# A change to a kernel

A Trainium2 kernel in Tile. Each change is traced through the code before it is run; then its result is given, and at the end why.

## The inputs

From the reference program:

~~~python
D_MODEL = 1024
BATCH = 1
SEQ = 512
DEPTH = 2
CHUNK = 64
N_META = 16
SB_HEADS = 8
SB_HEAD_DIM = 64
SB_WIDTH = SB_HEADS * SB_HEAD_DIM
CONV_CH = D_MODEL // 2
CONV_K = 31
D_FF = 2816
Q_BLOCK = 128
NORM_EPS = 1e-6
LN_EPS = 1e-5
IN_SIZES = [SB_WIDTH, SB_WIDTH, SB_WIDTH, CONV_CH, CONV_CH, D_MODEL, D_MODEL]
IN_SPLITS = [int(s) for s in np.cumsum(IN_SIZES)[:-1]]
IN_WIDTH = int(sum(IN_SIZES))
kernel_name = "hybrid_stickbreak_conformer_macaron"
_drawn_inputs = setup_inputs
def setup_inputs(seed: int = 0) -> dict:
    key = jax.random.key(seed)
    ks = iter(jax.random.split(key, 32))
    def w(shape, fan_in, scale=1.0):
        return jax.random.normal(next(ks), shape, jnp.float32) * (scale * fan_in ** -0.5)
    def gain(shape):
        return 1.0 + 0.05 * jax.random.normal(next(ks), shape, jnp.float32)
    def bias(shape):
        return 0.02 * jax.random.normal(next(ks), shape, jnp.float32)
    L_ = DEPTH
    return {
        "x": jax.random.normal(next(ks), (BATCH, SEQ, D_MODEL), jnp.float32),
        "meta": jax.random.normal(next(ks), (N_META, D_MODEL), jnp.float32),
        "ffn1_norm": gain((L_, D_MODEL)),
        "ffn1_w_gate": w((L_, D_MODEL, D_FF), D_MODEL),
        "ffn1_w_up": w((L_, D_MODEL, D_FF), D_MODEL),
        "ffn1_w_down": w((L_, D_FF, D_MODEL), D_FF),
        "mix_norm": gain((L_, D_MODEL)),
        "w_in": w((L_, D_MODEL, IN_WIDTH), D_MODEL),
        "w_attn_out": w((L_, SB_WIDTH, D_MODEL), SB_WIDTH),
        "conv_w": w((L_, CONV_K, CONV_CH), CONV_K),
        "conv_b": bias((L_, CONV_CH)),
        "conv_ln_g": gain((L_, CONV_CH)),
        "conv_ln_b": bias((L_, CONV_CH)),
        "w_conv_out": w((L_, CONV_CH, D_MODEL), CONV_CH),
        "w_out": w((L_, D_MODEL, D_MODEL), D_MODEL),
        "ffn2_norm": gain((L_, D_MODEL)),
        "ffn2_w_gate": w((L_, D_MODEL, D_FF), D_MODEL),
        "ffn2_w_up": w((L_, D_MODEL, D_FF), D_MODEL),
        "ffn2_w_down": w((L_, D_FF, D_MODEL), D_FF),
        "final_norm": gain((D_MODEL,)),
    }
def setup_inputs(seed=0):
    import zlib
    import numpy as np
    out = dict(_drawn_inputs(seed))
    spreads = {}
    factors = {'conv_b': 3.641, 'conv_ln_b': 6.856}
    for name, (base, spread) in spreads.items():
        noise = np.random.default_rng([zlib.crc32(name.encode()), seed]).standard_normal(out[name].shape)
        drawn = base * np.exp(spread * noise) if base else spread * noise
        out[name] = __import__('jax').numpy.asarray(drawn.astype(out[name].dtype))
    for name, factor in factors.items():
        out[name] = (out[name] * factor).astype(out[name].dtype)
    return out
~~~

## The kernel

This version passes the check below. Parts that the changes do not touch are left out, as marked.

~~~python
from contextlib import ExitStack, contextmanager
import concourse.bass as bass
import concourse.tile as tile
from concourse import mybir
from concourse._compat import with_exitstack
F32 = mybir.dt.float32
F32R = mybir.dt.float32r
BF16 = mybir.dt.bfloat16
AF = mybir.ActivationFunctionType
ALU = mybir.AluOpType
P = 128
D = 1024
SEQ = 512
META = 16
T = SEQ + META
HALF = T // 2
KD = D // P
DEPTH = 2
DFF = 2816
KF = DFF // P
THIRDS = ((0, 8), (8, 15), (15, 22))
CONV = 512
TAPS = 31
PAD = TAPS - 1
LATE = 1000000
EARLY = 3000
CONV_STEP = 4
GS_FILL = ((0,), (1,), (2,3), (4,5, 6, 7))
NEG = -1e30
N_NORM = 3 * DEPTH * KD + KD
C_CONVB = N_NORM
C_LNG = C_CONVB + DEPTH * 4
C_LNB = C_LNG + DEPTH * 4
C_CONVW = C_LNB + DEPTH * 4
N_PAR = C_CONVW + DEPTH * 4 * TAPS
C_ID = 0
C_TRI = 128
C_MASK = 256
C_L4 = 496
C_MS = 752
N_CONST = 784
@with_exitstack
def kernel_body(ctx, tc, hT, par, const, wg1, wu1, wd1, win, wao, wco, wout, wg2, wu2, wd2, out):
    nc = tc.nc
    act, dve, pool, pe = nc.scalar, nc.vector, nc.gpsimd, nc.tensor
    cst = ctx.enter_context(tc.tile_pool(name="cst", bufs=1))
    hpool = ctx.enter_context(tc.tile_pool(name="hpool", bufs=1))
    upool = ctx.enter_context(tc.tile_pool(name="upool", bufs=1))
    wpool = ctx.enter_context(tc.tile_pool(name="wpool", bufs=1))
    npool = ctx.enter_context(tc.tile_pool(name="npool", bufs=1))
    def f(ap):
        return ap.bitcast(F32)
    def split(x, hi, lo):
        act.copy(hi, x)
        dve.tensor_tensor(out=lo, in0=x, in1=f(hi), op=ALU.subtract)
    @contextmanager
    def priority(offset):
        old = tc.cur_priority
        tc.cur_priority = max(0, old + offset)
        yield
        tc.cur_priority = old
    NOSYNC = mybir.DependencyInfo(mybir.DependencyClass.NoSync, mybir.DependencyReason.DATA)
    SETS = {AF.Ln: "natural_log_exp_and_others", AF.Exp: "natural_log_exp_and_others",
            AF.Silu: "silu_and_others", AF.Sigmoid: "sigmoid_and_others"}
    table = {"set": None, "load": None, "acts": []}
    def fn(out, in_, func, **kw):
        need = SETS[func]
        if table["set"] != need:
            load = act.preload_act_table_set(need)
            for p in table["acts"]:
                tc.add_manual_dep(load.ins, p.ins.name, NOSYNC, reason="table order")
            table.update(set=need, load=load, acts=[])
        i = act.activation(out, in_, func, **kw)
        tc.add_manual_dep(i.ins, table["load"].ins.name, NOSYNC, reason="table order")
        table["acts"].append(i)
    FULL, XO = "full", "x"
    def pv(ps, mode):
        return ps[:, :, :HALF] if mode == FULL else ps[:, 0, :SEQ]
    def sv(t, mode):
        return t[:, :T].rearrange("p (a b) -> p a b", a=2) if mode == FULL else t[:, META:T]
    def ranges(mode):
        return ((0, 0, HALF), (1, HALF, HALF)) if mode == FULL else ((0, META, SEQ),)
    def tri(t, mode):
        return t[:, :T] if mode == FULL else t[:, META:T]
    units = []
    for l in range(DEPTH):
        for fi, (wg, wu, wd) in enumerate(((wg1, wu1, wd1), (wg2, wu2, wd2))):
            if fi == 1:
                for i in range(4):
                    units += [(("b", l, i), win[l, 16 + i], 8), (("a", l, i), win[l, 12 + i], 8)]
                for i in range(4):
                    units += [(("q", l, i), win[l, i], 8), (("k", l, i), win[l, 4 + i], 8), (("v", l, i), win[l, 8 + i], 8)]
                    if i:
                        units += [(("gs", l, j), win[l, 20 + j], 8) for j in GS_FILL[i - 1]]
                units += [(("gs", l, j), win[l, 20 + j], 8) for j in GS_FILL[3]]
                units += [(("ao", l, jj), wao[l, jj], 8) for jj in range(4)]
                units += [(("gc", l, j), win[l, 28 + j], 8) for j in range(8)]
                units += [(("co", l, jj), wco[l, jj], 8) for jj in range(4)]
                units += [(("wo", l, j), wout[l, j], 8) for j in range(8)]
            gu = []
            for m in range(KF):
                gu.append([((f"g{fi}", l, m), wg[l, m], 8), ((f"u{fi}", l, m), wu[l, m], 8)])
            for ti, (m0, m1) in enumerate(THIRDS):
                for m in range(m0 + (1 if ti else 0), m1):
                    units += gu[m]
                if ti < 2:
                    units += gu[m1]
                units += [((f"d{fi}", l, ti, j), wd[l, j, :, m0:m1], m1 - m0) for j in range(8)]
    LOOK = 3
    state = {"prep": 0, "use": 0}
    ready = {}
    def prep_unit():
        key, src, nk = units[state["prep"]]
        state["prep"] += 1
        raw = wpool.tile([P, 8, P], F32, tag="wr", bufs=3, name="wr")
        hi = wpool.tile([P, 8, P], F32R, tag="wh", bufs=4, name="wh")
        lo = wpool.tile([P, 8, P], F32R, tag="wl", bufs=4, name="wl")
        for a, b in ((0, 2), (2, nk)) if state["prep"] == 1 else ((0, nk),):
            nc.sync.dma_start(raw[:, a:b], src[:, a:b])
            split(raw[:, a:b], hi[:, a:b], lo[:, a:b])
        ready[key] = (hi, lo)
    def unit(*key):
        while state["prep"] < min(len(units), state["use"] + 1 + LOOK):
            prep_unit()
        assert units[state["use"]][0] == key, (units[state["use"]][0], key)
        state["use"] += 1
        return ready.pop(key)
    def gemm(ps, w, k0, nk, xs, mode):
        hi, lo = w
        for k in range(nk):
            xh, xl = xs[k]
            for pi, (wt, xt) in enumerate(((hi, xh), (hi, xl), (lo, xh))):
                for b, s, n in ranges(mode):
                    pe.matmul(ps[:, b, :n], wt[:, k0 + k, :], xt[:, s:s + n],
                              start=(k == 0 and pi == 0), stop=(k == nk - 1 and pi == 2))
    prm = cst.tile([P, N_PAR], F32, name="prm")
    nc.sync.dma_start(prm, par)
    h = [hpool.tile([P, T], F32, name=f"h{k}") for k in range(KD)]
    for k in range(KD):
        nc.sync.dma_start(h[k], hT[:, k])
        if k in (0, 3):
            prep_unit()
    cc = cst.tile([P, N_CONST], F32, name="cc")
    nc.sync.dma_start(cc, const)
    ident = cc[:, C_ID:C_ID + P]
    ones = cst.tile([P, P], F32, name="ones")
    pool.memset(ones, 1.0)
    onesm = cst.tile([P, P], F32R, name="onesm")
    dve.tensor_scalar(out=onesm, in0=ones, scalar1=-1.0, scalar2=None, op0=ALU.mult)
    trir = cst.tile([P, P], F32R, name="trir")
    dve.tensor_copy(trir, cc[:, C_TRI:C_TRI + P])
    identb = cst.tile([P, P], BF16, name="identb")
    dve.tensor_copy(identb, ident)
    maskb = cst.tile([P, 240], BF16, name="maskb")
    dve.tensor_copy(maskb, cc[:, C_MASK:C_MASK + 240])
    masksb = cst.tile([64, 32], BF16, name="masksb")
    dve.tensor_copy(masksb, cc[:64, C_MS:C_MS + 32])
    l4 = cc[:64, C_L4:C_L4 + 2 * P]
    bias = cst.tile([P, 4], F32, name="bias")
# ... lines 160 to 163 left out
    B_ONE, B_ZERO = bias[:, 2:3], bias[:, 3:4]
    def col(c):
        return prm[:, c:c + 1]
    def prepare(tp, k, ncol, st, mode=FULL):
        hk = tri(h[k], mode)
        uh = upool.tile([P, T], F32R, tag=f"uh{k}", bufs=1, name=f"uh{k}")
        ul = upool.tile([P, T], F32R, tag=f"ul{k}", bufs=1, name=f"ul{k}")
        act.activation(tri(uh, mode), hk, AF.Copy, scale=col(ncol + k))
        dve.scalar_tensor_tensor(out=tri(ul, mode), in0=hk, scalar=col(ncol + k), in1=f(tri(uh, mode)),
                                 op0=ALU.mult, op1=ALU.subtract)
        st.setdefault("u", []).append((uh, ul))
        squares(tp, k, st, mode)
    def squares(tp, k, st, mode):
        hk = tri(h[k], mode)
        sq = tp.tile([P, T], F32, tag="nt", bufs=3, name="sq")
        act.activation(tri(sq, mode), hk, AF.Square)
        if k == 0:
            st["sq0"] = sq
        else:
            if k == 1:
                st["sum"] = npool.tile([P, T], F32, tag="nsum", bufs=1, name="nsum")
            a = st["sq0"] if k == 1 else st["sum"]
            eng = dve if k >= KD - 2 else pool
            eng.tensor_tensor(out=tri(st["sum"], mode), in0=tri(a, mode), in1=tri(sq, mode), op=ALU.add)
    def rstd_from(tp, src, ps, n, eps, epscol, mode, dst):
        for b, s, w in ranges(mode):
            pe.matmul(ps[:, b, :w], ones, src[:, s:s + w], start=True, stop=True)
        x, y = (tp.tile([P, T], F32, tag="nt", bufs=3, name="nt") for _ in range(2))
        rsqrt(sv(dst, mode), sv(x, mode), sv(y, mode), pv(ps, mode), n, eps, epscol)
    def rsqrt(r, x, y, ps, n, eps, epscol):
        fn(r, ps, AF.Ln, bias=bias[:, epscol:epscol + 1], scale=1.0 / n)
        fn(r, r, AF.Exp, bias=B_ZERO, scale=-0.5)
        dve.tensor_scalar(out=x, in0=ps, scalar1=1.0 / n, scalar2=eps, op0=ALU.mult, op1=ALU.add)
        dve.tensor_tensor(out=y, in0=r, in1=r, op=ALU.mult)
        dve.scalar_tensor_tensor(out=y, in0=y, scalar=-0.5, in1=x, op0=ALU.mult, op1=ALU.mult)
        dve.scalar_tensor_tensor(out=r, in0=y, scalar=1.5, in1=r, op0=ALU.add, op1=ALU.mult)
    def rms_rstd(tp, st, psp, mode):
        dst = npool.tile([P, T], F32, tag="rstd", bufs=1, name="rstd")
        ps = psp.tile([P, 2, 512], F32, tag="ps", name="ps_n")
        rstd_from(tp, st["sum"], ps, D, 1e-6, 0, mode, dst)
        return dst
    def finish(fp, psp, w, nk, xs):
        W = SEQ // 2
        st, mode, k = fin, XO, KD - 1
        pn = psp.tile([P, 2, 512], F32, tag="ps", name="pn")
        sq = fp.tile([P, SEQ], F32, tag="nt", bufs=3, name="sq")
        rs = []
        for b in range(2):
            c = slice(META + b * W, META + b * W + W)
            o = slice(b * W, b * W + W)
            pd = psp.tile([P, 2, 512], F32, tag="ps", name="pd")
            hi, lo = w
            for kk in range(nk):
                xh, xl = xs[kk]
                for pi, (wt, xt) in enumerate(((hi, xh), (hi, xl), (lo, xh))):
                    pe.matmul(pd[:, 0, :W], wt[:, kk, :], xt[:, c], start=(kk == 0 and pi == 0),
                              stop=(kk == nk - 1 and pi == 2))
            if b == 0:
                for e in range(2):
                    pe.matmul(pn[:, e, :W], ones, st["sum"][:, META + e * W:META + e * W + W], start=True, stop=False)
            hk = h[k][:, c]
            dve.scalar_tensor_tensor(out=hk, in0=pd[:, 0, :W], scalar=0.5, in1=hk, op0=ALU.mult, op1=ALU.add)
            act.activation(sq[:, o], hk, AF.Square)
            act.activation(fin["hg"][:, k, o], hk, AF.Copy, scale=col(3 * DEPTH * KD + k))
            pe.matmul(pn[:, b, :W], ones, sq[:, o], start=False, stop=True)
            r, x, y = (fp.tile([P, W], F32, tag=f"f{n}", bufs=2, name=f"f{n}") for n in "rxy")
            rsqrt(r, x, y, pn[:, b, :W], D, 1e-6, 0)
            rs.append((o, r))
        for o, r in rs:
            for k0, k1, eng, q in ((0, 3, dve, nc.sync), (3, 6, dve, nc.scalar), (6, 8, pool, nc.sync)):
                t = fp.tile([P, k1 - k0, W], F32, tag=f"fo{k0}", bufs=2, name="fo")
                eng.tensor_tensor(out=t, in0=fin["hg"][:, k0:k1, o],
                                  in1=r.unsqueeze(1).to_broadcast([P, k1 - k0, W]), op=ALU.mult)
                q.dma_start(out[k0:k1, :, o].rearrange("k p t -> p k t"), t)
    fin = {}
    def finish_prepare(fp, k):
        if k == 0:
            fin["hg"] = fp.tile([P, KD, SEQ], F32, tag="hg", bufs=1, name="hg")
        act.activation(fin["hg"][:, k, :], tri(h[k], XO), AF.Copy, scale=col(3 * DEPTH * KD + k))
        squares(fp, k, fin, XO)
    def ffn(l, fi, st, mode, after):
        with tc.tile_pool(name=f"ffn{l}{fi}", bufs=1, reuse_waits="tile") as fp, \
                tc.tile_pool(name=f"psf{l}{fi}", bufs=4, space=bass.MemoryType.PSUM, reuse_waits="tile") as psp:
            a_parts = {}
            rstd = {}
            if not st:
                for k in range(KD):
                    prepare(fp, k, 0, st)
            def gate_up(m):
                pg = psp.tile([P, 2, 512], F32, tag="ps", name="pg")
                gemm(pg, unit(f"g{fi}", l, m), 0, KD, st["u"], mode)
                pu = psp.tile([P, 2, 512], F32, tag="ps", name="pu")
                gemm(pu, unit(f"u{fi}", l, m), 0, KD, st["u"], mode)
                if m == 0:
                    rstd["r"] = rms_rstd(fp, st, psp, mode)
                r = sv(rstd["r"], mode)
                g = fp.tile([P, T], F32, tag="g", bufs=3, name="g")
                u = fp.tile([P, T], F32, tag="up", bufs=3, name="up")
                dve.tensor_tensor(out=sv(g, mode), in0=pv(pg, mode), in1=r, op=ALU.mult)
                fn(tri(g, mode), tri(g, mode), AF.Silu)
                dve.tensor_tensor(out=sv(u, mode), in0=pv(pu, mode), in1=r, op=ALU.mult)
                ah = fp.tile([P, T], F32R, tag="ah", bufs=10, name="ah")
                al = fp.tile([P, T], F32R, tag="al", bufs=10, name="al")
                pool.tensor_tensor(out=tri(u, mode), in0=tri(u, mode), in1=tri(g, mode), op=ALU.mult)
                split(tri(u, mode), tri(ah, mode), tri(al, mode))
                a_parts[m] = (ah, al)
            for ti, (m0, m1) in enumerate(THIRDS):
                for m in range(m0 + (1 if ti else 0), m1):
                    gate_up(m)
                if ti < 2:
                    gate_up(m1)
                xs = [a_parts[m] for m in range(m0, m1)]
                for j in range(KD):
                    if after is finish_prepare and ti == 2 and j == KD - 1:
                        finish(fp, psp, unit(f"d{fi}", l, ti, j), m1 - m0, xs)
                        break
                    pd = psp.tile([P, 2, 512], F32, tag="ps", name="pd")
                    gemm(pd, unit(f"d{fi}", l, ti, j), 0, m1 - m0, xs, mode)
                    dve.scalar_tensor_tensor(out=sv(h[j], mode), in0=pv(pd, mode), scalar=0.5, in1=sv(h[j], mode),
                                             op0=ALU.mult, op1=ALU.add)
                    if ti == 2:
                        after(fp, j)
    PIECES = ((3, 272, 256, 0), (2, 256, 272, 112), (1, 128, 400, 112), (0, 16, 512, 128))
    def mixer(l, st, omode, after):
        last = omode == XO
        with ExitStack() as es:
            bp = es.enter_context(tc.tile_pool(name=f"mix{l}", bufs=1, reuse_waits="tile"))
            u = st["u"]
            rs = {}
            halves = {FULL: (slice(0, HALF), slice(HALF, T)), XO: (slice(META, T),)}
            def gemm_b(psp, w, k0, nk, xs, mode):
# ... lines 295 to 298 left out
                else:
                    outs = [(psp.tile([P, 512], F32, tag="ps", name="ps")[:, :s.stop - s.start], s) for s in halves[mode]]
# ... lines 301 to 307 left out
            def times(dst, outs, other, d0=0, taps=CONV_STEP):
                for ps, s in outs:
                    i = dve.tensor_tensor(out=dst[:, d0 + s.start:d0 + s.stop], in0=ps, in1=other[:, s], op=ALU.mult)
                last_evac[0] = i
                conv_some(taps, i)
# ... lines 313 to 315 left out
            def conv_some(n, behind):
                with priority(LATE):
                    while n and todo and todo[0][0] < len(uc):
                        i, k = todo.pop(0)
                        w0 = C_CONVW + (l * 4 + i) * TAPS
                        if k == 0:
                            ylist.append(bp.tile([P, PAD + T], F32, tag="cv", bufs=5, name=f"y{i}"))
# ... lines 323 to 329 left out
                        tc.add_manual_dep(t.ins, behind.ins.name, NOSYNC, reason="convolution in the gaps")
                        n -= 1
            def project(psp, *key, mode=FULL):
                return gemm_b(psp, unit(*key), 0, KD, u, mode)
            with tc.tile_pool(name=f"psm{l}", bufs=3, space=bass.MemoryType.PSUM, reuse_waits="tile") as psp, \
                    tc.tile_pool(name=f"psz{l}", bufs=2, space=bass.MemoryType.PSUM, reuse_waits="tile") as psz:
                def ztile():
                    return psz.tile([P, 2, 512], F32, tag="z", name="z")
                with tc.tile_pool(name=f"glu{l}", bufs=1, reuse_waits="tile") as glu:
                    for i in range(4):
                        outs = project(None, "b", l, i)
                        if i == 0:
                            rs["r"] = npool.tile([P, T], F32, tag="rstd", bufs=1, name="rstd")
                            rstd_from(glu, st["sum"], ztile(), D, 1e-6, 0, FULL, rs["r"])
                        t = glu.tile([P, T], F32, tag="tmp", bufs=3, name="tmp")
                        times(t, outs, rs["r"])
                        fn(t, t, AF.Sigmoid)
                        c = bp.tile([P, PAD + T], F32, tag="cv", bufs=5, name=f"uc{i}")
# ... lines 348 to 352 left out
                def gate_sb(j):
                    g = bp.tile([P, T], F32, tag=f"gs{j}", bufs=1, name=f"gs{j}")
                    times(g, project(psp, "gs", l, j, mode=omode), rs["r"])
                    gates.append(g)
                o_parts = []
                with tc.tile_pool(name=f"att{l}", bufs=1, reuse_waits="tile") as ap_:
                    def qkv(i):
                        ts = []
                        for nm, s, mode in (("q", 0.125, omode), ("k", 1.0, FULL), ("v", 1.0, FULL)):
                            t = ap_.tile([P, T], F32, tag="qkv", bufs=4, name=nm + "f")
                            for ps, c in project(psp, nm, l, i, mode=mode):
                                ev = dve.scalar_tensor_tensor(out=t[:, c], in0=ps, scalar=s, in1=rs["r"][:, c],
                                                              op0=ALU.mult, op1=ALU.mult)
                            conv_some(CONV_STEP, ev)
                            ts.append(t)
                        return ts
                    def softplus(dst, z, np_):
                        act.activation(dst, z, AF.Abs)
                        fn(dst, dst, AF.Exp, bias=bias[:np_, 3:4], scale=-1.0)
                        fn(dst, dst, AF.Ln, bias=bias[:np_, 2:3], scale=1.0)
                        dve.scalar_tensor_tensor(out=dst, in0=z, scalar=0.0, in1=dst, op0=ALU.max, op1=ALU.add)
                    def attend(i, qf, kf, vf):
                        QS, KH, KL = [], [], []
                        qc = META if last else 0
                        for hh in range(2):
                            r = slice(64 * hh, 64 * hh + 64)
                            o = slice(64 - 64 * hh, 128 - 64 * hh)
                            qs = ap_.tile([P, T], F32R, tag=f"qs{hh}", bufs=1, name="qs")
                            kh = ap_.tile([P, SEQ], F32R, tag=f"kh{hh}", bufs=1, name="kh")
                            kl = ap_.tile([P, SEQ], F32R, tag=f"kl{hh}", bufs=1, name="kl")
# ... lines 383 to 393 left out
                        kz = ap_.tile([P, 2, P], F32, tag="kz", bufs=1, name="kz")
# ... lines 395 to 404 left out
                        e4 = ap_.tile([64, 32], F32, tag="e4", bufs=2, name="e4")
                        a4 = ap_.tile([64, 32], F32, tag="a4", bufs=2, name="a4")
# ... lines 407 to 410 left out
                        corner = ap_.tile([P, 2, 16], F32, tag="corner", bufs=2, name="corner")
                        zc = zs[96:128, 0:64].rearrange("p (a b) -> p a b", a=2)[:, :, :16]
                        dve.tensor_copy(corner[96:128], zc)
                        pt = psp.tile([P, 512], F32, tag="ps", name="pt")
                        for t in range(4):
                            pe.transpose(pt[:, t * P:(t + 1) * P], vf[:, t * P:(t + 1) * P], ident)
                        v = ap_.tile([P, 4, P], F32, tag="v", bufs=2, name="v")
                        dve.tensor_copy(v.rearrange("p t c -> p (t c)"), pt)
                        vb = ap_.tile([64, 2, P], F32, tag="vb", bufs=2, name="vb")
                        pool.memset(vb, 0.0)
                        pt = psp.tile([P, 512], F32, tag="ps", name="pt2")
# ... lines 422 to 427 left out
                        oh = bp.tile([P, T], F32R, tag=f"oh{i}", bufs=1, name="oh")
                        ol = bp.tile([P, T], F32R, tag=f"ol{i}", bufs=1, name="ol")
# ... lines 430 to 433 left out
                        po = psz.tile([P, 512], F32, tag="o", bufs=1, name="po")
                        pe.matmul(po[:, 496:512], vb[:, 0, :], a4[:, :16], start=True, stop=False, skip_group_check=True)
                        later = []
                        for t, q0, n, m0 in PIECES:
# ... lines 438 to 447 left out
                            sp = ap_.tile([P, 2, 512], F32, tag="big", bufs=4, name="sp")[:, :, :n]
                            sh, sl = (ap_.tile([P, 2, n], F32R, tag=f"s{x}{t}" if t else "big", bufs=1 if t else 4,
# ... lines 450 to 463 left out
                            a = ap_.tile([P, 2, 512], F32, tag="big", bufs=4, name="a")[:, :, :n]
# ... lines 465 to 480 left out
            with tc.tile_pool(name=f"post{l}", bufs=1, reuse_waits="tile") as pp, \
                    tc.tile_pool(name=f"psq{l}", bufs=6, space=bass.MemoryType.PSUM, reuse_waits="tile") as psp:
# ... lines 483 to 490 left out
                def gate_conv(js):
                    for j in js:
                        g = pp.tile([P, T], F32, tag="gc", bufs=8, name="gc")
                        times(g, gemm_b(psp, unit("gc", l, j), 0, KD, u, omode), rs["r"])
                        gcs.append(g)
                def chan_sum(ts):
                    s = npool.tile([P, T], F32, tag="nsum", bufs=1, name="lsum")
                    pool.tensor_tensor(out=tri(s, omode), in0=tri(ts[0], omode), in1=tri(ts[1], omode), op=ALU.add)
                    for t in ts[2:]:
                        pool.tensor_tensor(out=tri(s, omode), in0=tri(s, omode), in1=tri(t, omode), op=ALU.add)
                    return s
# ... lines 502 to 504 left out
                ps = psp.tile([P, 2, 512], F32, tag="ln", bufs=1, name="ps_ln")
# ... lines 506 to 508 left out
                for i in range(4):
                    dve.scalar_tensor_tensor(out=sv(ylist[i], omode), in0=pv(ps, omode), scalar=-1.0 / CONV,
                                             in1=sv(ylist[i], omode), op0=ALU.mult, op1=ALU.add)
                    q = pp.tile([P, T], F32, tag="nt", bufs=3, name="lsq")
# ... lines 513 to 516 left out
                ps = psp.tile([P, 2, 512], F32, tag="ln", bufs=1, name="ps_ln")
                lr = pp.tile([P, T], F32, tag="lr", bufs=1, name="lr")
                rstd_from(pp, s, ps, CONV, 1e-5, 1, omode, lr)
                yc = []
                for i in range(4):
                    y = tri(ylist[i], omode)
                    dve.tensor_tensor(out=y, in0=y, in1=tri(lr, omode), op=ALU.mult)
                    sg = tri(pp.tile([P, T], F32, tag="nt", bufs=3, name="sg"), omode)
# ... lines 525 to 528 left out
                    yh = pp.tile([P, T], F32R, tag=f"yh{i}", bufs=1, name="yh")
                    yl = pp.tile([P, T], F32R, tag=f"yl{i}", bufs=1, name="yl")
# ... lines 531 to 536 left out
                for jj in range(4):
                    w = unit("co", l, jj)
                    for e in range(2):
# ... lines 540 to 545 left out
                        mh = mp.tile([P, T], F32R, tag=f"{mt}h{j}", bufs=1, name="mh")
                        ml = mp.tile([P, T], F32R, tag=f"{mt}l{j}", bufs=1, name="ml")
# ... lines 548 to 553 left out
    st = {}
# ... lines 555 to 565 left out
        st = st3
def kernel(**inputs):
    import numpy as np
    import concourse.bacc as bacc
    from concourse.bass_utils import run_bass_kernel_spmd
    a = {k: np.asarray(v) for k, v in inputs.items()}
    def tiles(w, group=1):
        L, K, N = w.shape
        kt, nt = K // P, N // P
        w = w.reshape(L, kt, P, nt // group, group, P).transpose(0, 3, 2, 4, 1, 5)
        return np.ascontiguousarray(w.reshape(L, nt // group, P, group * kt, P))
    def chan(v):
        return v.reshape(-1, P).T
    hT = np.concatenate([a["meta"], a["x"][0]], axis=0).T.reshape(KD, P, T).transpose(1, 0, 2)
    norms = np.stack([a["ffn1_norm"], a["mix_norm"], a["ffn2_norm"]], axis=1)
    cw = a["conv_w"].reshape(DEPTH, TAPS, 4, P).transpose(3, 0, 2, 1).reshape(P, -1)
    par = np.concatenate([chan(norms), chan(a["final_norm"]), chan(a["conv_b"]), chan(a["conv_ln_g"]),
                          chan(a["conv_ln_b"]), cw], axis=1)
    const = np.zeros((P, N_CONST), np.float32)
    j, s = np.arange(P)[:, None], np.arange(P)[None, :]
    const[:, C_ID:C_ID + P] = np.eye(P)
# ... lines 587 to 590 left out
    for e in range(2):
        r = slice(32 * e, 32 * e + 16)
        const[r, C_L4 + 32 * e:C_L4 + 32 * e + 16] = const[:16, C_TRI:C_TRI + 16]
        const[r, C_L4 + P * e + 127] = -1.0
        const[r, C_MS:C_MS + 32] = np.tile(const[:16, C_MASK + 112:C_MASK + 128], (1, 2))
    arrays = {
        "hT": hT, "par": par, "const": const,
        "wg1": tiles(a["ffn1_w_gate"]), "wu1": tiles(a["ffn1_w_up"]), "wd1": tiles(a["ffn1_w_down"]),
        "win": tiles(a["w_in"]), "wao": tiles(a["w_attn_out"], 2), "wco": tiles(a["w_conv_out"], 2),
        "wout": tiles(a["w_out"]),
        "wg2": tiles(a["ffn2_w_gate"]), "wu2": tiles(a["ffn2_w_up"]), "wd2": tiles(a["ffn2_w_down"]),
    }
    nc = bacc.Bacc("TRN2", target_bir_lowering=False, num_devices=1)
    args = []
    for k in list(arrays):
        arrays[k] = np.ascontiguousarray(arrays[k])
        args.append(nc.dram_tensor(k, arrays[k].shape, F32, kind="ExternalInput").ap())
    args.append(nc.dram_tensor("outT", (KD, P, SEQ), F32, kind="ExternalOutput").ap())
# ... lines 609 to 614 left out
~~~

## The check

Each version is built for the chip and then run in the instruction-level simulator with its race detector on. The run must end, and the outputs must be finite and agree with the reference within bounds. A version can fail by a data race, a semaphore race, a deadlock, NaN or inf, wrong values, a read of memory that it has not written, or a refusal by the build. The simulator fills memory that was never written with NaN and refuses most reads of bytes that still belong to an earlier tile. Tile gives a tile its slot at its first write; tiles of one tag take their slots in the order in which the code first writes them, while other ready work may be reordered; a deadlock over slots is found when the kernel is built.

## Change 1, to the kernel above

~~~diff
--- before.py
+++ after.py
@@ -18,7 +18,8 @@
 DEPTH = 2
 DFF = 2816
 KF = DFF // P
-THIRDS = ((0, 8), (8, 15), (15, 22))
+GROUPS = ((0, 6), (6, 12), (12, 18), (18, 22))
+PLAIN = 2
 CONV = 512
 TAPS = 31
 PAD = TAPS - 1
@@ -40,7 +41,7 @@
 C_MS = 752
 N_CONST = 784
 @with_exitstack
-def kernel_body(ctx, tc, hT, par, const, wg1, wu1, wd1, win, wao, wco, wout, wg2, wu2, wd2, out):
+def kernel_body(ctx, tc, hT, par, const, wg1, wu1, wq1, wd1, win, wao, wco, wout, wg2, wu2, wq2, wd2, out):
     nc = tc.nc
     act, dve, pool, pe = nc.scalar, nc.vector, nc.gpsimd, nc.tensor
     cst = ctx.enter_context(tc.tile_pool(name="cst", bufs=1))
@@ -73,6 +74,9 @@
         i = act.activation(out, in_, func, **kw)
         tc.add_manual_dep(i.ins, table["load"].ins.name, NOSYNC, reason="table order")
         table["acts"].append(i)
+    QUAD = ("w11", "s1", "s2", "w21", "s3", "w22", "s4")
+    RAW_OF = {"w11": 0, "w22": 1, "w21": 3}
+    DONE = {"w11": ("w11",), "s1": (), "s2": (), "w21": (), "s3": ("s3",), "w22": ("w22",), "s4": ("s1", "w21")}
     FULL, XO = "full", "x"
     def pv(ps, mode):
         return ps[:, :, :HALF] if mode == FULL else ps[:, 0, :SEQ]
@@ -84,7 +88,7 @@
         return t[:, :T] if mode == FULL else t[:, META:T]
     units = []
     for l in range(DEPTH):
-        for fi, (wg, wu, wd) in enumerate(((wg1, wu1, wd1), (wg2, wu2, wd2))):
+        for fi, (wg, wu, wq, wd) in enumerate(((wg1, wu1, wq1, wd1), (wg2, wu2, wq2, wd2))):
             if fi == 1:
                 for i in range(4):
                     units += [(("b", l, i), win[l, 16 + i], 8), (("a", l, i), win[l, 12 + i], 8)]
@@ -97,41 +101,94 @@
                 units += [(("gc", l, j), win[l, 28 + j], 8) for j in range(8)]
                 units += [(("co", l, jj), wco[l, jj], 8) for jj in range(4)]
                 units += [(("wo", l, j), wout[l, j], 8) for j in range(8)]
-            gu = []
-            for m in range(KF):
-                gu.append([((f"g{fi}", l, m), wg[l, m], 8), ((f"u{fi}", l, m), wu[l, m], 8)])
-            for ti, (m0, m1) in enumerate(THIRDS):
-                for m in range(m0 + (1 if ti else 0), m1):
-                    units += gu[m]
-                if ti < 2:
-                    units += gu[m1]
-                units += [((f"d{fi}", l, ti, j), wd[l, j, :, m0:m1], m1 - m0) for j in range(8)]
+            for m in range(PLAIN):
+                units += [((f"g{fi}", l, m), wg[l, m], 8), ((f"u{fi}", l, m), wu[l, m], 8)]
+            m = PLAIN
+            for gi, (m0, m1) in enumerate(GROUPS):
+                while m < m1:
+                    units += [((n, fi, l, m), wq[l, (m - PLAIN) // 2], n) for n in QUAD]
+                    m += 2
+                units += [((f"d{fi}", l, gi, j), wd[l, j, :, m0:m1], m1 - m0) for j in range(8)]
     LOOK = 3
-    state = {"prep": 0, "use": 0}
-    ready = {}
+    RAW = 4
+    state = {"prep": 0, "use": 0, "fetch": 0, "out": 0, "sums": 0, "raw": 1}
+    ready, raws = {}, {}
+    quads = {"pool": None, "of": None}
+    def raw_of(n):
+        key, src, nk = units[n]
+        if nk in QUAD:
+            return (key, src[:, RAW_OF[nk]], 8) if nk in RAW_OF else None
+        return key, src, nk
+    fetches = []
+    for n, (key, src, nk) in enumerate(units):
+        if nk == "w11":
+            fetches += [n, n + 5, n + 3]
+        elif nk not in QUAD:
+            fetches.append(n)
+    def fetch():
+        while state["fetch"] < len(fetches) and state["out"] < state["raw"]:
+            key, src, nk = raw_of(fetches[state["fetch"]])
+            first = state["fetch"] == 0
+            state["fetch"] += 1
+            state["out"] += 1
+            raw = wpool.tile([P, 8, P], F32, tag="wr", bufs=RAW, name="wr")
+            for a, b in ((0, 2), (2, nk)) if first else ((0, nk),):
+                nc.sync.dma_start(raw[:, a:b], src[:, a:b])
+            raws[key] = raw
+    def fetch_sums():
+        n = state["sums"]
+        while n < len(units) and units[n][2] != "w11":
+            n += 1
+        if n == len(units) or units[n][0][1:3] != quads["of"]:
+            return
+        state["sums"] = n + 1
+        (_, *at), src, _ = units[n]
+        for name, first in (("s1", 0), ("s3", 1)):
+            t = quads["pool"].tile([P, 8, P], F32, tag=name, bufs=2, name=name)
+            nc.sync.dma_start(t, src[:, first])
+            pool.dma_start(t, src[:, 2], accum_op=ALU.add)
+            raws[(name, *at)] = t
     def prep_unit():
-        key, src, nk = units[state["prep"]]
+        n = state["prep"]
+        key, src, nk = units[n]
         state["prep"] += 1
-        raw = wpool.tile([P, 8, P], F32, tag="wr", bufs=3, name="wr")
+        fetch()
         hi = wpool.tile([P, 8, P], F32R, tag="wh", bufs=4, name="wh")
         lo = wpool.tile([P, 8, P], F32R, tag="wl", bufs=4, name="wl")
-        for a, b in ((0, 2), (2, nk)) if state["prep"] == 1 else ((0, nk),):
-            nc.sync.dma_start(raw[:, a:b], src[:, a:b])
-            split(raw[:, a:b], hi[:, a:b], lo[:, a:b])
         ready[key] = (hi, lo)
+        if nk not in QUAD:
+            raw = raws.pop(key)
+            for a, b in ((0, 2), (2, nk)) if n == 0 else ((0, nk),):
+                split(raw[:, a:b], hi[:, a:b], lo[:, a:b])
+            state["out"] -= 1
+        else:
+            at = key[1:]
+            if nk == "w11" and at[-1] > PLAIN:
+                fetch_sums()
+            if nk in ("s2", "s4"):
+                x, y = raws[("s1", *at)], raws[("w22" if nk == "s2" else "w21", *at)]
+                dve.tensor_tensor(out=x, in0=x, in1=y, op=ALU.add)
+            split(raws[("s1" if nk in ("s2", "s4") else nk, *at)], hi, lo)
+            for d in DONE[nk]:
+                del raws[(d, *at)]
+                state["out"] -= d in RAW_OF
+        if state["raw"] > 1:
+            fetch()
     def unit(*key):
         while state["prep"] < min(len(units), state["use"] + 1 + LOOK):
+            if units[state["prep"]][2] in QUAD and quads["pool"] is None:
+                break
             prep_unit()
         assert units[state["use"]][0] == key, (units[state["use"]][0], key)
         state["use"] += 1
         return ready.pop(key)
-    def gemm(ps, w, k0, nk, xs, mode):
+    def gemm(ps, w, k0, nk, xs, mode, a=0, b=None):
         hi, lo = w
-        for k in range(nk):
+        for k in range(a, nk if b is None else b):
             xh, xl = xs[k]
             for pi, (wt, xt) in enumerate(((hi, xh), (hi, xl), (lo, xh))):
-                for b, s, n in ranges(mode):
-                    pe.matmul(ps[:, b, :n], wt[:, k0 + k, :], xt[:, s:s + n],
+                for c, s, n in ranges(mode):
+                    pe.matmul(ps[:, c, :n], wt[:, k0 + k, :], xt[:, s:s + n],
                               start=(k == 0 and pi == 0), stop=(k == nk - 1 and pi == 2))
     prm = cst.tile([P, N_PAR], F32, name="prm")
     nc.sync.dma_start(prm, par)
@@ -140,6 +197,7 @@
         nc.sync.dma_start(h[k], hT[:, k])
         if k in (0, 3):
             prep_unit()
+    state["raw"] = RAW
     cc = cst.tile([P, N_CONST], F32, name="cc")
     nc.sync.dma_start(cc, const)
     ident = cc[:, C_ID:C_ID + P]
@@ -172,6 +230,7 @@
         dve.scalar_tensor_tensor(out=tri(ul, mode), in0=hk, scalar=col(ncol + k), in1=f(tri(uh, mode)),
                                  op0=ALU.mult, op1=ALU.subtract)
         st.setdefault("u", []).append((uh, ul))
+        st["ncol"] = ncol
         squares(tp, k, st, mode)
     def squares(tp, k, st, mode):
         hk = tri(h[k], mode)
@@ -197,21 +256,20 @@
         dve.tensor_tensor(out=y, in0=r, in1=r, op=ALU.mult)
         dve.scalar_tensor_tensor(out=y, in0=y, scalar=-0.5, in1=x, op0=ALU.mult, op1=ALU.mult)
         dve.scalar_tensor_tensor(out=r, in0=y, scalar=1.5, in1=r, op0=ALU.add, op1=ALU.mult)
-    def rms_rstd(tp, st, psp, mode):
+    def rms_rstd(tp, st, ps, mode):
         dst = npool.tile([P, T], F32, tag="rstd", bufs=1, name="rstd")
-        ps = psp.tile([P, 2, 512], F32, tag="ps", name="ps_n")
         rstd_from(tp, st["sum"], ps, D, 1e-6, 0, mode, dst)
         return dst
-    def finish(fp, psp, w, nk, xs):
+    def finish(fp, ptile, w, nk, xs, rstd):
         W = SEQ // 2
         st, mode, k = fin, XO, KD - 1
-        pn = psp.tile([P, 2, 512], F32, tag="ps", name="pn")
+        pn = ptile("pb")
         sq = fp.tile([P, SEQ], F32, tag="nt", bufs=3, name="sq")
         rs = []
         for b in range(2):
             c = slice(META + b * W, META + b * W + W)
             o = slice(b * W, b * W + W)
-            pd = psp.tile([P, 2, 512], F32, tag="ps", name="pd")
+            pd = ptile()
             hi, lo = w
             for kk in range(nk):
                 xh, xl = xs[kk]
@@ -222,7 +280,9 @@
                 for e in range(2):
                     pe.matmul(pn[:, e, :W], ones, st["sum"][:, META + e * W:META + e * W + W], start=True, stop=False)
             hk = h[k][:, c]
-            dve.scalar_tensor_tensor(out=hk, in0=pd[:, 0, :W], scalar=0.5, in1=hk, op0=ALU.mult, op1=ALU.add)
+            t = fp.tile([P, T], F32, tag="dt", bufs=2, name="dt")[:, c]
+            dve.scalar_tensor_tensor(out=t, in0=pd[:, 0, :W], scalar=0.5, in1=rstd[:, c], op0=ALU.mult, op1=ALU.mult)
+            dve.tensor_tensor(out=hk, in0=hk, in1=t, op=ALU.add)
             act.activation(sq[:, o], hk, AF.Square)
             act.activation(fin["hg"][:, k, o], hk, AF.Copy, scale=col(3 * DEPTH * KD + k))
             pe.matmul(pn[:, b, :W], ones, sq[:, o], start=False, stop=True)
@@ -242,47 +302,148 @@
         act.activation(fin["hg"][:, k, :], tri(h[k], XO), AF.Copy, scale=col(3 * DEPTH * KD + k))
         squares(fp, k, fin, XO)
     def ffn(l, fi, st, mode, after):
+        TH = (T if mode == FULL else SEQ) // 2
+        t0 = T - 2 * TH
+        halves = (slice(t0, t0 + TH), slice(t0 + TH, T))
         with tc.tile_pool(name=f"ffn{l}{fi}", bufs=1, reuse_waits="tile") as fp, \
-                tc.tile_pool(name=f"psf{l}{fi}", bufs=4, space=bass.MemoryType.PSUM, reuse_waits="tile") as psp:
+                tc.tile_pool(name=f"psf{l}{fi}", bufs=2, space=bass.MemoryType.PSUM, reuse_waits="tile") as psp:
             a_parts = {}
-            rstd = {}
+            norm = {}
             if not st:
                 for k in range(KD):
                     prepare(fp, k, 0, st)
+            def ptile(tag="ps"):
+                return psp.tile([P, 2, 512], F32, tag=tag, bufs=2 if tag == "ps" else 1, name="p" + tag[-1])
+            def parts(u, m):
+                ah = fp.tile([P, T], F32R, tag="ah", bufs=6, name="ah")
+                al = fp.tile([P, T], F32R, tag="al", bufs=6, name="al")
+                split(tri(u, mode), tri(ah, mode), tri(al, mode))
+                a_parts[m] = (ah, al)
             def gate_up(m):
-                pg = psp.tile([P, 2, 512], F32, tag="ps", name="pg")
+                pg = ptile()
                 gemm(pg, unit(f"g{fi}", l, m), 0, KD, st["u"], mode)
-                pu = psp.tile([P, 2, 512], F32, tag="ps", name="pu")
+                pu = ptile()
                 gemm(pu, unit(f"u{fi}", l, m), 0, KD, st["u"], mode)
                 if m == 0:
-                    rstd["r"] = rms_rstd(fp, st, psp, mode)
-                r = sv(rstd["r"], mode)
+                    norm["r"] = rms_rstd(fp, st, ptile("pb"), mode)
                 g = fp.tile([P, T], F32, tag="g", bufs=3, name="g")
-                u = fp.tile([P, T], F32, tag="up", bufs=3, name="up")
-                dve.tensor_tensor(out=sv(g, mode), in0=pv(pg, mode), in1=r, op=ALU.mult)
+                u = fp.tile([P, T], F32, tag="up", bufs=2, name="up")
+                dve.tensor_tensor(out=sv(g, mode), in0=pv(pg, mode), in1=sv(norm["r"], mode), op=ALU.mult)
                 fn(tri(g, mode), tri(g, mode), AF.Silu)
-                dve.tensor_tensor(out=sv(u, mode), in0=pv(pu, mode), in1=r, op=ALU.mult)
-                ah = fp.tile([P, T], F32R, tag="ah", bufs=10, name="ah")
-                al = fp.tile([P, T], F32R, tag="al", bufs=10, name="al")
-                pool.tensor_tensor(out=tri(u, mode), in0=tri(u, mode), in1=tri(g, mode), op=ALU.mult)
-                split(tri(u, mode), tri(ah, mode), tri(al, mode))
-                a_parts[m] = (ah, al)
-            for ti, (m0, m1) in enumerate(THIRDS):
-                for m in range(m0 + (1 if ti else 0), m1):
+                dve.tensor_tensor(out=sv(u, mode), in0=pv(pu, mode), in1=sv(g, mode), op=ALU.mult)
+                parts(u, m)
+            def sums(sp):
+                out = []
+                for kk in range(KD // 2):
+                    ua = sp.tile([P, 2, TH], F32, tag="ua", bufs=1, name="ua")
+                    ub = sp.tile([P, 2, TH], F32, tag="ub", bufs=1, name="ub")
+                    for e, t in enumerate((ua, ub)):
+                        k = 2 * kk + e
+                        act.activation(t.rearrange("p a b -> p (a b)"), tri(h[k], mode), AF.Copy, scale=col(st["ncol"] + k))
+                    s = sp.tile([P, 4, TH], F32, tag="sr", bufs=1, name="sr")
+                    for i, x, y, op in ((0, ua[:, 1], ub[:, 1], ALU.subtract), (1, s[:, 0], ua[:, 0], ALU.subtract),
+                                        (2, ua[:, 0], ua[:, 1], ALU.subtract), (3, ub[:, 0], s[:, 1], ALU.add)):
+                        dve.tensor_tensor(out=s[:, i], in0=x, in1=y, op=op)
+                    sh = sp.tile([P, 4, TH], F32R, tag=f"sh{kk}", bufs=1, name="sh")
+                    sl = sp.tile([P, 4, TH], F32R, tag=f"sl{kk}", bufs=1, name="sl")
+                    split(s, sh, sl)
+                    out.append((sh, sl))
+                return out
+            def quad(sp, m):
+                S = quads["S"]
+                def x(t, k):
+                    return [tuple(p[:, halves[t]] for p in st["u"][2 * kk + k]) for kk in range(KD // 2)]
+                def sx(i):
+                    return [tuple(p[:, i] for p in S[kk]) for kk in range(KD // 2)]
+                def products(ps, name, xs, start=False):
+                    hi, lo = unit(name, fi, l, m)
+                    for e in range(2):
+                        for kk, (xh, xl) in enumerate(xs):
+                            for pi, (wt, xt) in enumerate(((hi, xh), (hi, xl), (lo, xh))):
+                                pe.matmul(ps[:, e, :TH], wt[:, 4 * e + kk, :], xt, start=start and kk == 0 and pi == 0,
+                                          stop=kk == 3 and pi == 2, skip_group_check=True)
+                def v(t):
+                    return t[:, :, :TH]
+                g = [fp.tile([P, T], F32, tag="g", bufs=3, name="g") for _ in range(2)]
+                u = [fp.tile([P, T], F32, tag="up", bufs=2, name="up") for _ in range(2)]
+                def out(c, n, t):
+                    s = halves[t]
+                    dve.tensor_tensor(out=g[n][:, s], in0=c[:, 0, :TH], in1=norm["r"][:, s], op=ALU.mult)
+                    fn(g[n][:, s], g[n][:, s], AF.Silu)
+                    dve.tensor_tensor(out=u[n][:, s], in0=c[:, 1, :TH], in1=g[n][:, s], op=ALU.mult)
+                A = ptile()
+                products(A, "w11", x(0, 0), True)
+                B = ptile("pb")
+                act.copy(v(B), v(A))
+                G = ptile()
+                products(G, "s1", sx(0), True)
+                q = sp.tile([P, 2, TH], F32, tag="q", bufs=1, name="q")
+                act.copy(q, v(G))
+                products(B, "s2", sx(1))
+                E = ptile("pe")
+                dve.scalar_tensor_tensor(out=v(E), in0=v(B), scalar=-1.0, in1=q, op0=ALU.mult, op1=ALU.add)
+                products(A, "w21", x(0, 1))
+                out(A, 0, 0)
+                products(B, "s3", sx(2))
+                c22 = sp.tile([P, 2, TH], F32, tag="c22", bufs=1, name="c22")
+                dve.scalar_tensor_tensor(out=c22, in0=v(B), scalar=-1.0, in1=q, op0=ALU.mult, op1=ALU.add)
+                products(E, "w22", sx(3))
+                out(c22, 1, 1)
+                out(E, 1, 0)
+                parts(u[1], m + 1)
+                products(B, "s4", x(1, 1))
+                out(B, 0, 1)
+                parts(u[0], m)
+            def down(gi):
+                m0, m1 = GROUPS[gi]
+                last = gi == len(GROUPS) - 1
+                xs = [a_parts[m] for m in range(m0, m1)]
+                nk = m1 - m0
+                tags = ("ps", "ps", "pb", "pe")
+                def update(j, pd):
+                    t = fp.tile([P, T], F32, tag="dt", bufs=2, name="dt")
+                    dve.scalar_tensor_tensor(out=sv(t, mode), in0=pv(pd, mode), scalar=0.5, in1=sv(norm["r"], mode),
+                                             op0=ALU.mult, op1=ALU.mult)
+                    (dve if last else pool).tensor_tensor(out=tri(h[j], mode), in0=tri(h[j], mode), in1=tri(t, mode),
+                                                          op=ALU.add)
+                    if last:
+                        after(fp, j)
+                ws = [unit(f"d{fi}", l, gi, j) for j in range(2)]
+                pds = [ptile() for j in range(2)]
+                for k0, k1 in ((0, nk - 2), (nk - 2, nk)):
+                    for j in range(2):
+                        gemm(pds[j], ws[j], 0, nk, xs, mode, k0, k1)
+                for j in range(2):
+                    update(j, pds[j])
+                for j in range(2, KD):
+                    if last and after is finish_prepare and j == KD - 1:
+                        finish(fp, ptile, unit(f"d{fi}", l, gi, j), nk, xs, norm["r"])
+                        break
+                    pd = ptile(tags[j % 4])
+                    gemm(pd, unit(f"d{fi}", l, gi, j), 0, nk, xs, mode)
+                    update(j, pd)
+            with tc.tile_pool(name=f"quad{l}{fi}", bufs=1, reuse_waits="tile") as sp:
+                quads.update(pool=sp, of=(fi, l))
+                fetch_sums()
+                fetch_sums()
+                for m in range(PLAIN):
                     gate_up(m)
-                if ti < 2:
-                    gate_up(m1)
-                xs = [a_parts[m] for m in range(m0, m1)]
-                for j in range(KD):
-                    if after is finish_prepare and ti == 2 and j == KD - 1:
-                        finish(fp, psp, unit(f"d{fi}", l, ti, j), m1 - m0, xs)
-                        break
-                    pd = psp.tile([P, 2, 512], F32, tag="ps", name="pd")
-                    gemm(pd, unit(f"d{fi}", l, ti, j), 0, m1 - m0, xs, mode)
-                    dve.scalar_tensor_tensor(out=sv(h[j], mode), in0=pv(pd, mode), scalar=0.5, in1=sv(h[j], mode),
-                                             op0=ALU.mult, op1=ALU.add)
-                    if ti == 2:
-                        after(fp, j)
+                    if m == 0:
+                        quads["S"] = sums(sp)
+                for tag in ("pb", "pe"):
+                    ps = ptile(tag)
+                    uh = st["u"][0][0]
+                    for e in range(2):
+                        pe.matmul(ps[:, e, :TH], uh[:, :P], uh[:, halves[0]], start=True, stop=True)
+                m = PLAIN
+                for gi, (m0, m1) in enumerate(GROUPS):
+                    while m < m1:
+                        quad(sp, m)
+                        m += 2
+                    if gi < len(GROUPS) - 1:
+                        down(gi)
+                quads["pool"] = None
+            down(len(GROUPS) - 1)
     PIECES = ((3, 272, 256, 0), (2, 256, 272, 112), (1, 128, 400, 112), (0, 16, 512, 128))
     def mixer(l, st, omode, after):
         last = omode == XO
@@ -574,6 +735,11 @@
         kt, nt = K // P, N // P
         w = w.reshape(L, kt, P, nt // group, group, P).transpose(0, 3, 2, 4, 1, 5)
         return np.ascontiguousarray(w.reshape(L, nt // group, P, group * kt, P))
+    def blocks(*ws):
+        b = np.stack([w[:, :, PLAIN * P:].reshape(DEPTH, KD // 2, 2, P, -1, 2, P) for w in ws])
+        b = b.transpose(1, 5, 4, 3, 6, 0, 2, 7)
+        b = np.stack([b[:, :, :, 0, 0], b[:, :, :, 1, 1], b[:, :, :, 0, 1], b[:, :, :, 1, 0]], axis=3)
+        return np.ascontiguousarray(b.reshape(DEPTH, -1, P, 4, 8, P))
     def chan(v):
         return v.reshape(-1, P).T
     hT = np.concatenate([a["meta"], a["x"][0]], axis=0).T.reshape(KD, P, T).transpose(1, 0, 2)
@@ -595,10 +761,12 @@
         const[r, C_MS:C_MS + 32] = np.tile(const[:16, C_MASK + 112:C_MASK + 128], (1, 2))
     arrays = {
         "hT": hT, "par": par, "const": const,
-        "wg1": tiles(a["ffn1_w_gate"]), "wu1": tiles(a["ffn1_w_up"]), "wd1": tiles(a["ffn1_w_down"]),
+        "wg1": tiles(a["ffn1_w_gate"]), "wu1": tiles(a["ffn1_w_up"]), "wq1": blocks(a["ffn1_w_gate"], a["ffn1_w_up"]),
+        "wd1": tiles(a["ffn1_w_down"]),
         "win": tiles(a["w_in"]), "wao": tiles(a["w_attn_out"], 2), "wco": tiles(a["w_conv_out"], 2),
         "wout": tiles(a["w_out"]),
-        "wg2": tiles(a["ffn2_w_gate"]), "wu2": tiles(a["ffn2_w_up"]), "wd2": tiles(a["ffn2_w_down"]),
+        "wg2": tiles(a["ffn2_w_gate"]), "wu2": tiles(a["ffn2_w_up"]), "wq2": blocks(a["ffn2_w_gate"], a["ffn2_w_up"]),
+        "wd2": tiles(a["ffn2_w_down"]),
     }
     nc = bacc.Bacc("TRN2", target_bir_lowering=False, num_devices=1)
     args = []
~~~

### Trace

1. Diff, in order.
   - Constants: `THIRDS` becomes `GROUPS` (6, 6, 6, 4) and `PLAIN = 2`. The signature gains `wq1`, `wq2`.
   - `QUAD`, `RAW_OF`, `DONE`: seven products per pair of DFF columns.
   - `units`: plain pairs, then seven entries per quad, then the downs.
   - `fetch`, `fetch_sums`, `prep_unit`: tag `wr` goes from 3 to 4 slots. New tags `s1`, `s3` (2 slots each) are filled by a DMA plus an accumulating DMA from the gpsimd queue.
   - `gemm` takes a k range. `prepare` stores `ncol`.
   - `rms_rstd` and `finish` take PSUM from `ptile`; `finish` applies rstd.
   - `ffn`: PSUM tags `ps` (2), `pb`, `pe`. Pool `quad` holds `ua`, `ub`, `sr`, `sh*`, `sl*`, `q`, `c22`. Dummy matmuls go into `pb` and `pe`.
   - Host: `blocks` builds `wq1`, `wq2`.

2. Host layout. `blocks` stacks to (ws, L, kk, k, p, pair, n, c), and the transpose gives (L, pair, p, k, n, ws, kk, c). Indices 0..3 are then W11, W22, W12, W21. `RAW_OF` uses 0, 1, 3 and the sums add index 2. The inner 8 is 4·e+kk, as in `wt[:, 4 * e + kk, :]`. The k half is the parity of the K tile, matching `st["u"][2 * kk + k]`. There are 2560/256 = 10 pairs, and the quads run m = 2..20. The layout agrees.

3. Algebra, with a, b, c, d = x00, x01, x10, x11. The `sr` rows are c−d, c−d−a, a−c, b+c−d−a. s1 = W11+W12, s2 = s1+W22, s3 = W22+W12, s4 = s2+W21.
   - A = aW11 + bW21.
   - B after s2 = (c−d)W11 + (c−d−a)(W12+W22), and q = (c−d)(W11+W12).
   - E = q−B = aW12 − (c−d−a)W22; adding the w22 product gives aW12 + bW22.
   - c22 = q − (B + (a−c)s3) = cW12 + dW22.
   - B + d·s4 = cW11 + dW21.
   
   All four blocks and their `out(c, n, t)` indices are right. The rstd left off u is restored by `in1=sv(norm["r"], mode)` in `update`.

4. Raw slots. The fetch order is w11, w22, w21 (n, n+5, n+3). With out < 4: w11, w22, w21 and the next w11 occupy slots 0..3. Consuming w11 admits the next w22, consuming w22 admits the next w21, so releases follow fetch order. Sums for m = 2 and 4 are fetched at the start; the w11 prep of m = 4 fetches m = 6, after s4 of m = 2 has been traced. Both slots cycle cleanly. The accumulating DMA reads and writes the same tile as the first DMA, and Tile's tracked dependence makes it wait.

5. Does `ws = [unit(...) for j in range(2)]` deadlock? The second `unit` preps a fifth `wh` tile before d0's matmuls are traced. That split must wait for d0's matmuls, but those need only d0's parts, `xs` and PSUM, none of which lies behind the fifth split. Other ready work may be scheduled ahead, so there is no cycle.

6. PSUM. `ps` 2×2 + `pb` 2 + `pe` 2 = 8 banks. B and E are seeded by ScalarE and VectorE and then accumulated with `start=False`. The Trainium skill's PSUM page says engine writes leave the written bits alone, so a seed survives only where an earlier matmul set the bit. That is the purpose of the dummy `pe.matmul(ps[:, e, :TH], ...)`. Later `down` writes with start set the bits of 264 columns in each bank (FULL) or 512 in bank 0 (XO). Bank 1 in XO keeps its bits. The seeds hold. Each VectorE instruction here has at most one PSUM input, and GpSimd touches only SBUF.

7. What do the dummy matmuls read? `uh[:, :P]` is the stationary operand, columns 0..127, and `uh[:, halves[0]]` is the moving one. In FULL mode `tri` is columns 0..527, all written by `prepare`. In XO mode `t0 = 528 − 512 = 16`, so the moving slice is 16..271 and is covered. The stationary slice still begins at column 0.

8. Who writes columns 0..15 of that `uh` in XO mode? `prepare` makes a new tile, `upool.tile([P, T], F32R, tag=f"uh{k}", bufs=1, ...)`, and writes `tri(uh, mode)`. In XO this is `t[:, META:T]`, columns 16..527. The slot is single, so columns 0..15 still belong to the earlier tile of that tag, and no printed line writes them under the new name.

9. Is `prepare` called with XO? The calls for the last layer's second FFN are left out (lines 555 to 565). The only printed call, `prepare(fp, k, 0, st)`, uses the default, so the `mode` argument can only serve an omitted call, and XO is the only other mode. That FFN runs in XO, since `finish` and `finish_prepare` fix XO and the old `gemm` read only 16..527. The old code therefore never needed columns 0..15; the new read does. If the omitted call used FULL, the read would be legal.

10. Space in the first FFN, in bytes per partition. Constants about 6800, h 16896, u 33792, weights 49152, npool 4224: about 110864. `fp`: 22 × 2112 = 46464. `quad`: four of 2112 (`ua`, `ub`, `q`, `c22`) = 8448, `sr` 4224, `sh`/`sl` 33792, `s1`/`s3` 16384: 62848. The sum is about 220176, against the skill's roughly 208 KiB usable (212992). It overruns if every tag holds its place for the pool's life. If the 12672 minus 4224 bytes of `ua`, `ub` and `sr` return after `sums`, the total is about 211728 and fits. `hg` appearing in `fp` only after `quad` closes shows that placement follows first use, but the printed lines do not settle release. This stays an open risk of a build refusal.

11. Remaining places. `finish` takes `pb` for `pn` and `ps` for `pd`, and rstd columns 16..527 were written by `rsqrt`. `dt` is written before it is read in each piece. `ah` has 6 slots for groups of at most 6. These hold.

12. Weighing. The algebra, slot order and written bits hold. Two dangers remain: the space sum, which depends on the builder's placement, and the dummy's stationary read of 16 columns that the XO tile never writes. The second follows from printed lines except for one omitted call, whose mode the signature strongly implies. The forecast is that the last FFN's `uh[:, :P]` is refused as a read of another tile's bytes, with a build refusal for space as the runner-up.

Verdict before the run: it reads memory that it has not written, or goes out of bounds (chance of passing: 22 in 100).

### Result

The version was refused by the build.

~~~text
ValueError: Not enough space for pool "quad00" with 61.375 kb per partition, max_allocated=0 in MemoryType.SB. There was 54.1875 kb per partition left
  Pool allocated at kernel.py:425
  line 778, in kernel: kernel_body(tc, *args)
~~~

## Trying a fix

Step 10 found it: its 62848 bytes are `quad00`'s 61.375 kb, against 54.1875 kb left, 7360 bytes short. Pools reserve whole sizes. A repair needs slot sharing, three `wr` slots for the mixer too, a later pool for `hg`, and step 8's column start.

~~~diff
--- before.py
+++ after.py
@@ -111,5 +111,5 @@
                 units += [((f"d{fi}", l, gi, j), wd[l, j, :, m0:m1], m1 - m0) for j in range(8)]
     LOOK = 3
-    RAW = 4
+    RAW = 3
     state = {"prep": 0, "use": 0, "fetch": 0, "out": 0, "sums": 0, "raw": 1}
     ready, raws = {}, {}
@@ -336,6 +336,6 @@
                 out = []
                 for kk in range(KD // 2):
-                    ua = sp.tile([P, 2, TH], F32, tag="ua", bufs=1, name="ua")
-                    ub = sp.tile([P, 2, TH], F32, tag="ub", bufs=1, name="ub")
+                    ua = sp.tile([P, 2, TH], F32, tag="q", bufs=1, name="ua")
+                    ub = sp.tile([P, 2, TH], F32, tag="c22", bufs=1, name="ub")
                     for e, t in enumerate((ua, ub)):
                         k = 2 * kk + e
@@ -395,5 +395,5 @@
                 out(B, 0, 1)
                 parts(u[0], m)
-            def down(gi):
+            def down(gi, tp=None):
                 m0, m1 = GROUPS[gi]
                 last = gi == len(GROUPS) - 1
@@ -408,5 +408,5 @@
                                                           op=ALU.add)
                     if last:
-                        after(fp, j)
+                        after(tp, j)
                 ws = [unit(f"d{fi}", l, gi, j) for j in range(2)]
                 pds = [ptile() for j in range(2)]
@@ -418,5 +418,5 @@
                 for j in range(2, KD):
                     if last and after is finish_prepare and j == KD - 1:
-                        finish(fp, ptile, unit(f"d{fi}", l, gi, j), nk, xs, norm["r"])
+                        finish(tp, ptile, unit(f"d{fi}", l, gi, j), nk, xs, norm["r"])
                         break
                     pd = ptile(tags[j % 4])
@@ -435,5 +435,5 @@
                     uh = st["u"][0][0]
                     for e in range(2):
-                        pe.matmul(ps[:, e, :TH], uh[:, :P], uh[:, halves[0]], start=True, stop=True)
+                        pe.matmul(ps[:, e, :TH], uh[:, t0:t0 + P], uh[:, halves[0]], start=True, stop=True)
                 m = PLAIN
                 for gi, (m0, m1) in enumerate(GROUPS):
@@ -444,5 +444,6 @@
                         down(gi)
                 quads["pool"] = None
-            down(len(GROUPS) - 1)
+            with tc.tile_pool(name=f"tail{l}{fi}", bufs=1, reuse_waits="tile") as tp:
+                down(len(GROUPS) - 1, tp)
     PIECES = ((3, 272, 256, 0), (2, 256, 272, 112), (1, 128, 400, 112), (0, 16, 512, 128))
     def mixer(l, st, omode, after):
~~~

Three `wr` slots return 4096 bytes and sharing `q` and `c22` saves 4224, leaving 960 spare. Raw releases stay in fetch order w11, w22, w21, so three slots cycle. The last FFN's `hg`, `f*` and `fo*` now take space after `quad11` closes, and the mixer keeps its old base. The dummy reads only columns written in XO. Remaining risks are the fifth `wh` tile in `down`, which may deadlock, and left-out callers of `after`. Chance of passing: 70 in 100.

The patched version passed the check.

The check passed, so the space total and the three `wr` slots hold together, and the fifth `wh` tile in `down` brought no deadlock. The patch cures the fault for the check by reserving less (not run on a chip). It gives up the fourth raw slot and lets `q` and `c22` wait for `sums`. No hunk was tested alone, the `t0` read included, so it is not shown that a repair needs every one of them, as the text before the patch says. By the printed tags and sizes of its pools `mix` and `att`, the mixer as it stands needs three `wr` slots. `sr` still holds 4224 bytes after `sums`.

## Why change 1 failed

The rule comes from the message: a pool must fit whole when it is placed, with every `tag` counted at its `bufs`, so tiles used only in `sums` count for all of `quad`. Before the change, `ffn` opened no SBUF pool besides `fp`. In the first FFN `fp` held 29 slots of 2112, 61248 bytes, and the `wr` ring was one slot smaller.

On a chip. The build refuses this version, so no program exists and nothing reaches a chip.

The trace in hindsight. Step 10 formed the right sum and a total of about 220176 against 212992. It then reduced the overrun to an open risk by allowing that `ua`, `ub` and `sr` "return after `sums`", and took `hg` as evidence that placement follows first use. The printed code shows no such thing: each `tag` with its `bufs` belongs to a pool opened by one `with`, and `hg` belongs to the pool `fp`, whatever time it is written.

Step 12 then ranked a read in a later FFN above a refusal that comes before any instruction runs. Step 10 also summed only the first FFN. In the last one, `hg` (16384), the `f` tags (6144) and the `fo` tags (16384) bring `fp` to 85376. With `quad` at 61440 that makes 146816 against 101952, so a refusal there was likely too (not run); the `tail` pool removes it together with three `wr` slots and the sharing of `q` and `c22`.

The stationary read `uh[:, :P]` of steps 7 to 9 was never reached. The patched version starts it at `t0`, so no run shows whether it would have failed.

To carry over. When a change adds a pool, a tag or a slot, add the full `bufs` times size of every tag of all pools open together, without crediting tags used only briefly, and do it for each call, the one with extra tags included. An overrun there is met by the build before any fault at run time.
